# A change to a kernel

A Trainium2 kernel in Tile. Each change is traced through the code before it is run; then its result is given, and at the end why.

## The inputs

From the reference program:

~~~python
D_MODEL = 1024
BATCH = 1
SEQ = 512
DEPTH = 2
N_MIXERS = 2
N_CONV_LAYERS = (DEPTH + 1) // 2
N_MLA_LAYERS = DEPTH // 2
N_DENSE_LAYERS = (DEPTH + 1) // 2
N_MOE_LAYERS = DEPTH // 2
CONV_WIDTH = 3
N_HEADS = 8
QK_NOPE_DIM = 128
QK_ROPE_DIM = 64
QK_HEAD_DIM = QK_NOPE_DIM + QK_ROPE_DIM
V_HEAD_DIM = 128
Q_LORA_RANK = 384
KV_LORA_RANK = 256
ROPE_THETA = 10000.0
Q_BLOCK = 128
D_FF_DENSE = 2816
N_EXPERTS = 8
TOP_K = 2
D_FF_EXPERT = 2048
EPS = 1e-6
kernel_name = "hybrid_shortconv_mla_moe_trunk"
_drawn_inputs = setup_inputs
def setup_inputs(seed: int = 0) -> dict:
    key = jax.random.key(seed)
    ks = jax.random.split(key, 24)
    f32 = jnp.float32
    res_scale = (2 * DEPTH) ** -0.5
    def w(k, shape, fan_in, extra=1.0):
        return jax.random.normal(k, shape, f32) * (fan_in ** -0.5) * extra
    def gain(k, shape):
        return 1.0 + 0.02 * jax.random.normal(k, shape, f32)
    x = jax.random.normal(ks[0], (BATCH, SEQ, D_MODEL), f32)
    start = jax.random.randint(ks[1], (BATCH, 1), 0, 4096, dtype=jnp.int32)
    positions = (start + jnp.arange(SEQ, dtype=jnp.int32)[None, :]).astype(jnp.int32)
    return {
        "x": x,
        "positions": positions,
        "norm_mix": gain(ks[2], (DEPTH, D_MODEL)),
        "norm_ffn": gain(ks[3], (DEPTH, D_MODEL)),
        "conv_w_in": w(ks[4], (N_CONV_LAYERS, D_MODEL, 3 * D_MODEL), D_MODEL),
        "conv_w": w(ks[5], (N_CONV_LAYERS, CONV_WIDTH, D_MODEL), CONV_WIDTH),
        "conv_w_out": w(ks[6], (N_CONV_LAYERS, D_MODEL, D_MODEL), D_MODEL, res_scale),
        "mla_w_down": w(ks[7], (N_MLA_LAYERS, D_MODEL, Q_LORA_RANK + KV_LORA_RANK + QK_ROPE_DIM), D_MODEL),
        "mla_q_a_norm": gain(ks[8], (N_MLA_LAYERS, Q_LORA_RANK)),
        "mla_kv_a_norm": gain(ks[9], (N_MLA_LAYERS, KV_LORA_RANK)),
        "mla_w_uq": w(ks[10], (N_MLA_LAYERS, Q_LORA_RANK, N_HEADS * QK_HEAD_DIM), Q_LORA_RANK),
        "mla_w_ukv": w(ks[11], (N_MLA_LAYERS, KV_LORA_RANK, N_HEADS * (QK_NOPE_DIM + V_HEAD_DIM)), KV_LORA_RANK),
        "mla_q_norm": gain(ks[12], (N_MLA_LAYERS, QK_HEAD_DIM)),
        "mla_k_norm": gain(ks[13], (N_MLA_LAYERS, QK_HEAD_DIM)),
        "mla_w_o": w(ks[14], (N_MLA_LAYERS, N_HEADS * V_HEAD_DIM, D_MODEL), N_HEADS * V_HEAD_DIM, res_scale),
        "ffn_w_gate": w(ks[15], (N_DENSE_LAYERS, D_MODEL, D_FF_DENSE), D_MODEL),
        "ffn_w_up": w(ks[16], (N_DENSE_LAYERS, D_MODEL, D_FF_DENSE), D_MODEL),
        "ffn_w_down": w(ks[17], (N_DENSE_LAYERS, D_FF_DENSE, D_MODEL), D_FF_DENSE, res_scale),
        "moe_router": w(ks[18], (N_MOE_LAYERS, D_MODEL, N_EXPERTS), D_MODEL),
        "moe_w_gate": w(ks[19], (N_MOE_LAYERS, N_EXPERTS, D_MODEL, D_FF_EXPERT), D_MODEL),
        "moe_w_up": w(ks[20], (N_MOE_LAYERS, N_EXPERTS, D_MODEL, D_FF_EXPERT), D_MODEL),
        "moe_w_down": w(ks[21], (N_MOE_LAYERS, N_EXPERTS, D_FF_EXPERT, D_MODEL), D_FF_EXPERT, res_scale),
    }
def setup_inputs(seed=0):
    import zlib
    import numpy as np
    out = dict(_drawn_inputs(seed))
    spreads = {}
    factors = {'norm_ffn': 2.747,
     'mla_q_a_norm': 8.0,
     'mla_kv_a_norm': 7.525,
     'mla_q_norm': 8.0,
     'mla_k_norm': 8.0}
    for name, (base, spread) in spreads.items():
        noise = np.random.default_rng([zlib.crc32(name.encode()), seed]).standard_normal(out[name].shape)
        drawn = base * np.exp(spread * noise) if base else spread * noise
        out[name] = __import__('jax').numpy.asarray(drawn.astype(out[name].dtype))
    for name, factor in factors.items():
        out[name] = (out[name] * factor).astype(out[name].dtype)
    return out
~~~

## The kernel

This version passes the check below. Parts that the changes do not touch are left out, as marked.

~~~python
import math
from contextlib import ExitStack
from functools import partial
from itertools import chain
import concourse.bass as bass
import concourse.tile as tile
from concourse import mybir
from concourse.bass import ds
from concourse._compat import with_exitstack
F32 = mybir.dt.float32
F32R = mybir.dt.float32r
BF16 = mybir.dt.bfloat16
# ... lines 13 to 15 left out
AX = mybir.AxisListType
PSUM = bass.MemoryType.PSUM
DRAM = bass.MemoryType.DRAM
P = 128
T = 512
D = 1024
NB = D // P
TB = T // P
EPS = 1e-6
H = 8
NE = 8
CAP = 152
# ... lines 28 to 30 left out
CW = 2176
# ... lines 32 to 36 left out
V_QN = 61
V_KN = 62
NV = 63
class Stream:
    def __init__(self, nc, raw_pool, pool, chunks, ahead, raws):
# ... lines 42 to 45 left out
        self.raw, self.hi, self.lo = {}, {}, {}
# ... lines 47 to 64 left out
    def split_hi(self):
# ... lines 66 to 68 left out
        hi = self.pool.tile([P, wt], F32R, name="w_hi", tag="w_hi", bufs=self.ahead + 1)
        self.nc.scalar.copy(hi[:, :w], self.raw[k][:, :w])
        self.hi[k] = hi
        self.n_split += 1
    def split_lo(self):
# ... lines 74 to 76 left out
        lo = self.pool.tile([P, wt], lo_dt, name="w_lo", tag="w_lo", bufs=self.ahead + 1)
        self.nc.vector.tensor_tensor(lo[:, :w], self.raw.pop(k)[:, :w], self.hi[k][:, :w].bitcast(F32), ALU.subtract)
        self.lo[k] = lo
        self.n_lo += 1
    def split(self, parts=None):
# ... lines 82 to 86 left out
        raw = self.raw.pop(k)
        hi = self.hi[k] = self.pool.tile([P, CW], F32R, name="w_hi", tag="w_hi", bufs=self.ahead + 1)
        lo = self.lo[k] = self.pool.tile([P, CW], F32R, name="w_lo", tag="w_lo", bufs=self.ahead + 1)
# ... lines 90 to 92 left out
        for n in parts:
            s = slice(a, a + n)
            self.nc.scalar.copy(hi[:, s], raw[:, s])
            self.nc.vector.tensor_tensor(lo[:, s], raw[:, s], hi[:, s].bitcast(F32), ALU.subtract)
            a += n
            yield
    def chunk(self):
        self.k += 1
        if self.manual:
            return self.hi[self.k], self.lo[self.k]
        while self.n_split < min(self.k + self.ahead + 1, self.limit):
            while self.n_raw < min(self.n_split + self.raws, self.raw_limit):
                list(self.load())
            list(self.split())
        self.hi.pop(self.k - 1, None)
        self.lo.pop(self.k - 1, None)
        return self.hi[self.k], self.lo[self.k]
    def block(self):
# ... lines 111 to 115 left out
        return self.hi[self.k][:, s], self.lo[self.k][:, s]
# ... lines 117 to 122 left out
def hybrid_trunk_kernel(ctx, tc, xT_in, pos_in, vecs_in, rope_g, invf_in, ident_in, cst_in, info_in, dslot_in, gain_in,
# ... lines 124 to 127 left out
    tt = nc.vector.tensor_tensor
    ts = nc.vector.tensor_scalar
    stt = nc.vector.scalar_tensor_tensor
    cpool = ctx.enter_context(tc.tile_pool(name="cpool", bufs=1))
# ... lines 132 to 135 left out
    for n in ("h0", "h1", "h2", "o0", "h3", "o1", "o2", "o3"):
        i = int(n[1])
        chunks.append((w_hp[i], 2176, F32R) if n[0] == "h" else (w_o[i], 2048, F32R))
# ... lines 139 to 144 left out
    xT = right(ctx, "xtpool").tile([P, NB, T], F32, name="xT")
# ... lines 146 to 152 left out
    for kb in range(NB):
        next(first)
        if kb == 0:
            nc.sync.dma_start(vec, vecs_in)
        if kb == 5:
            next(first)
        nc.sync.dma_start(xT[:, kb, :], xT_in[:, kb, :])
    list(first)
# ... lines 161 to 174 left out
    def constants(pool):
# ... lines 176 to 190 left out
        tt(rt, rt, vec[:, V_FFN1:V_FFN1 + NB][:, :, None].to_broadcast([P, NB, NE]), ALU.mult)
# ... lines 192 to 206 left out
    def col(i):
        return vec[:, i:i + 1]
# ... lines 209 to 216 left out
    def rsqrt(out_t, m, tmp):
# ... lines 218 to 221 left out
        ts(tmp, tmp, -0.5, 1.5, op0=ALU.mult, op1=ALU.add)
# ... lines 223 to 229 left out
    def sumsq(acc, kb, src, pool):
        if kb == 0:
            act(acc, src, AF.Square)
        else:
            sq = pool.tile([P, T], F32, name="sq", tag="sq")
            act(sq, src, AF.Square)
            tt(acc, acc, sq, ALU.add)
    def split_x(xs, kb, g, pool):
        xh, xl, acc = xs
        act(xh[:, kb, :], xT[:, kb, :], AF.Copy, scale=col(g + kb))
        stt(xl[:, kb, :], xT[:, kb, :], col(g + kb), xh[:, kb, :].bitcast(F32), op0=ALU.mult, op1=ALU.subtract)
        sumsq(acc, kb, xT[:, kb, :], pool)
    def tok_sums(ps, acc):
        for tb in range(TB):
# ... lines 244 to 246 left out
    with tc.tile_pool(name="dn", bufs=1) as dn, tc.tile_pool(name="dt", bufs=2) as dt, \
            tc.tile_pool(name="dps", bufs=8, space=PSUM) as dps:
        def psum():
            return dps.tile([P, T], F32, name="ps", tag="ps")
        def norm_bcast(acc):
            ps = psum()
            mm(ps, ones, acc, start=True, stop=True)
            m = dt.tile([P, T], F32, name="t1")
            ts(m, ps, 1.0 / D, EPS, op0=ALU.mult, op1=ALU.add)
# ... lines 256 to 262 left out
        ps = psum()
# ... lines 264 to 266 left out
        rows0 = [psum() for _ in range(3)]
        first = chain(ws.split(parts[0]), ws.split(parts[1]))
        ws.manual = True
        for kb in range(NB):
            next(first)
            if kb == 5:
                next(first)
# ... lines 274 to 276 left out
        list(first)
# ... lines 278 to 284 left out
        for i in range(NB):
            pc, pu, pb = rows0 if i == 0 else [psum() for _ in range(3)]
            if i:
                row3(pc, NB, xs[0], xs[1])
                row3(pu, NB, xs[0], xs[1])
                row3(pb, NB, xs[0], xs[1])
            if i == 0:
                r = norm_bcast(xs[2])
                r2 = dn.tile([P, T], F32, name="r2")
                tt(r2, r, r, ALU.mult)
            c = dt.tile([P, T], F32, name="t1")
            tt(c, pc, r2, ALU.mult)
            vp = vpad[i % 2]
            tt(vp[:, 2:], pu, c, ALU.mult)
            y = dt.tile([P, T], F32, name="t2")
            act(y, vp[:, 0:T], AF.Copy, scale=col(V_CONV + i))
            stt(y, vp[:, 1:T + 1], col(V_CONV + 8 + i), y, op0=ALU.mult, op1=ALU.add)
            stt(y, vp[:, 2:T + 2], col(V_CONV + 16 + i), y, op0=ALU.mult, op1=ALU.add)
            b = dt.tile([P, T], F32, name="t1")
            tt(b, pb, r, ALU.mult)
            tt(y, y, b, ALU.mult)
            nc.scalar.copy(gh[:, i, :], y)
            tt(gl[:, i, :], y, gh[:, i, :].bitcast(F32), ALU.subtract)
            if i == 1:
                tables = rope_tables(tc, rope_pool, dt, pos_in, invf_in, rope_g)
                constants(dt)
        xs = new_xs()
        for fo in range(NB):
            ps = psum()
            row3(ps, NB, gh, gl)
            tt(xT[:, fo, :], ps, xT[:, fo, :], ALU.add)
            split_x(xs, fo, V_FFN0, dt)
        for half in range(2):
            ah = dn.tile([P, 11, T], F32R, name="ah")
            al = dn.tile([P, 11, T], F32R, name="al")
            for f in range(11):
                pg, pu = psum(), psum()
                row3(pg, NB, xs[0], xs[1])
                row3(pu, NB, xs[0], xs[1])
                if half == 0 and f == 0:
                    r = norm_bcast(xs[2])
                g = dt.tile([P, T], F32, name="t1")
                tt(g, pg, r, ALU.mult)
                act(g, g, AF.Silu)
                u = dt.tile([P, T], F32, name="t2")
                tt(u, pu, r, ALU.mult)
                tt(u, u, g, ALU.mult)
                nc.scalar.copy(ah[:, f, :], u)
                tt(al[:, f, :], u, ah[:, f, :].bitcast(F32), ALU.subtract)
            if half == 1:
                xs = new_xs()
            for fo in range(NB):
                ps = psum()
                row3(ps, 11, ah, al)
                tt(xT[:, fo, :], ps, xT[:, fo, :], ALU.add)
                if half == 1:
                    split_x(xs, fo, V_MIX1, dt)
    man = ExitStack()
    man.enter_context(tc.manual_schedule())
    ws.manual = True
    list(ws.load())
    mctx = ExitStack()
    mp = mctx.enter_context(tc.tile_pool(name="mp", bufs=1))
    mps = mctx.enter_context(tc.tile_pool(name="mps", bufs=8, space=PSUM))
    mt = mctx.enter_context(tc.tile_pool(name="mt", bufs=2))
    m1ctx = ExitStack()
    m1 = m1ctx.enter_context(tc.tile_pool(name="m1", bufs=1))
    def psum():
        return mps.tile([P, T], F32, name="ps", tag="ps")
    def small(shape, name, bufs=2):
        return spool.tile([P] + shape, F32, name=name, tag=f"s_{name}", bufs=bufs)
    def bc(ap, shape):
        return ap[:, :, None].to_broadcast(shape)
    def split_ps(hi, lo, ps, g=None):
        if g is None:
            nc.scalar.copy(hi, ps)
            tt(lo, ps, hi.bitcast(F32), ALU.subtract)
        else:
            act(hi, ps, AF.Copy, scale=g)
            stt(lo, ps, g, hi.bitcast(F32), op0=ALU.mult, op1=ALU.subtract)
# ... lines 365 to 379 stand in the diff
    m = cpool.tile([P, 12], F32, name="m12")
    rs = cpool.tile([P, 12], F32, name="rs12")
    r1sq = cpool.tile([P, 4], F32, name="r1sq")
    ssr = cpool.tile([P, 4], F32, name="ssr")
    sc2 = cpool.tile([P, 8], F32, name="sc2")
    r1, s_cq, s_ckv = rs[:, 0:4], rs[:, 4:8], rs[:, 8:12]
    def down_mm():
# ... lines 387 to 392 stand in the diff
        if i in (0, 3):
            act(acc_kv if i else acc_q, ps, AF.Square)
        else:
            acc = acc_q if i < 3 else acc_kv
            sq = mt.tile([P, T], F32, name="sq", tag="p", bufs=3)
            act(sq, ps, AF.Square)
            tt(acc, acc, sq, ALU.add)
        stt(cl[:, i, :], ps, col(g), ch[:, i, :].bitcast(F32), op0=ALU.mult, op1=ALU.subtract)
    def token_scale(c, acc, n):
        ps = psum()
        tok_sums(ps[:, 0:4], acc)
        mc = m[:, c:c + 4]
        if c:
            tt(mc, ps[:, 0:4], r1sq, ALU.mult)
            ts(mc, mc, 1.0 / n, EPS, op0=ALU.mult, op1=ALU.add)
        else:
            ts(mc, ps[:, 0:4], 1.0 / n, EPS, op0=ALU.mult, op1=ALU.add)
        rsqrt_s(rs[:, c:c + 4], mc)
        if c:
            tt(rs[:, c:c + 4], rs[:, c:c + 4], r1, ALU.mult)
        else:
            tt(r1sq, r1, r1, ALU.mult)
    def rope(dst, src, nh, which):
        t = [tables[:, which, i, :, None, :].to_broadcast([P, TB, nh, 32]) for i in range(4)]
        a = mt.tile([P, TB, nh, 32], F32, name="ra", tag=f"ra{nh}", bufs=1)
        b = mt.tile([P, TB, nh, 32], F32, name="rb2", tag=f"rb{nh}", bufs=1)
        x1, x2 = src[:, :, :, 0:32], src[:, :, :, 32:64]
        tt(a, x1, t[0], ALU.mult)
        tt(b, x2, t[1], ALU.mult)
        tt(dst[:, :, :, 0:32], a, b, ALU.subtract)
        tt(a, x2, t[2], ALU.mult)
        tt(b, x1, t[3], ALU.mult)
        tt(dst[:, :, :, 32:64], a, b, ALU.add)
    b8 = [P, TB, 2]
    class Pair:
        def __init__(s, hp):
            s.hp = hp
            s.n_h, s.n_o = (0, 1, 2, 4)[hp], (3, 5, 6, 7)[hp]
            s.qT, s.kT = {}, {}
        def begin(s):
            s.q_sb = mp.tile([P, TB, 2, 192], F32, name="q_sb")
            s.k_sb = mp.tile([P, TB, 2, P], F32, name="k_sb")
            s.v = [mt.tile([P, TB, 2, P], F32R, name=n) for n in ("vh", "vl")]
            s.ssq, s.ssk = small([TB, 2], "ssq"), small([TB, 2], "ssk")
        def arenas(s):
# ... lines 438 to 462 stand in the diff
            ps = psum()[:, 0:384]
            for kc in range(3):
                w_s = slice(kc * 384, (kc + 1) * 384)
# ... lines 466 to 471 stand in the diff
                act(junk, ps[:, h * 192:(h + 1) * 192], AF.Square, accum_out=s.ssq[:, tb, h:h + 1])
        def k_scales(s):
            s_k, a_k = small([TB, 2], "s_k"), small([TB, 2], "a_k")
            ssk = s.ssk
            tt(ssk, ssk, bc(sc2[:, 4:8], b8), ALU.mult)
            tt(ssk, ssk, bc(ssr, b8), ALU.add)
# ... lines 478 to 491 stand in the diff
        def q_scales(s):
# ... lines 493 to 518 stand in the diff
            rp = slice(64 * h, 64 * h + 64)
            ps = psum()
            i = 0
            for a, b in ((0, 0), (0, 1), (1, 0)):
                mm(ps[:, 0:n], s.qT[h][a][:, q_s], s.kT[h][b][:, 0:n], start=i == 0, stop=False)
                i += 1
# ... lines 525 to 537 stand in the diff
            ts(s.p[:, 0:n], s.p[:, 0:n], s.rsum, None, op0=ALU.mult)
            return s.p
        def probs(s, qb, p):
            if qb == 0:
                s.pt = [mp.tile([P, TB, T], F32R, name=n) for n in ("pth", "ptl")]
            n = (qb + 1) * P
            q_s = slice(qb * P, n)
# ... lines 545 to 552 stand in the diff
            for kb in range(TB):
                k_s = slice(kb * P, T)
# ... lines 555 to 561 stand in the diff
                b_s = slice((2 * fo + h) * P, (2 * fo + h + 1) * P)
                mm(ps, wh[:, b_s], s.o[0][:, h, :], start=h == 0, stop=False)
                mm(ps, wh[:, b_s], s.o[1][:, h, :], start=False, stop=False)
                mm(ps, wl[:, b_s], s.o[0][:, h, :], start=False, stop=h == 1)
# ... lines 566 to 634 stand in the diff
        def put(i, *fs):
            f[i].extend(fs)
        kv, q = [[partial(g, tb) for tb in range(TB)] for g in (nxt.kv, nxt.q)] if nxt else (None, None)
        o = [partial(prv.out_row, fo) for fo in range(NB)] if prv else None
# ... lines 639 to 653 stand in the diff
            put(2, q[1], nxt.k_scales, q[2], o[0])
            put(3, q[3], o[1], nxt.q_rope, o[2])
            put(4, nxt.tr_kr, nxt.q_scales, partial(nxt.tr_k, 0), o[3])
            put(5, partial(nxt.tr_q, 0), nxt.tr_qr, o[4])
            put(6, o[5], o[6])
            put(7, o[7])
        else:
            put(2, o[0])
            put(3, o[1], o[2])
# ... lines 663 to 699 stand in the diff
    mraw = ctx.enter_context(tc.tile_pool(name="mraw", bufs=1, reuse_waits="tile"))
    wmoe = ctx.enter_context(tc.tile_pool(name="wmoe", bufs=1, reuse_waits="tile"))
    fp = ctx.enter_context(tc.tile_pool(name="fp", bufs=2, reuse_waits="tile"))
    octx, pctx = ExitStack(), ExitStack()
    ot = octx.enter_context(tc.tile_pool(name="ot", bufs=2, reuse_waits="tile"))
    ips = ctx.enter_context(tc.tile_pool(name="ips", bufs=1, space=PSUM, reuse_waits="tile"))
    lps = pctx.enter_context(tc.tile_pool(name="lps", bufs=1, space=PSUM, reuse_waits="tile"))
    ops = pctx.enter_context(tc.tile_pool(name="ops", bufs=5, space=PSUM, reuse_waits="tile"))
    plt = lps.tile([P, T], F32, name="plt")
    misc = lps.tile([P, T], F32, name="misc")
    pl = misc[:, 0:64].rearrange("p (t k e) -> p t k e", t=TB, k=2)
    pss = misc[:, 64:64 + TB]
    pc = misc[:, 72:112].rearrange("p (t e) -> p t e", e=NE)
    ws.k, ws.raw_pool, ws.raws, ws.raw_limit = n_dense - 1, mraw, 5, len(chunks)
    ws.raw_0, ws.raws2 = n_dense, 1
    for _ in range(5):
        list(ws.load())
    split = {}
    def logits(fo):
        xh, xl = split.pop(fo)
        mm(plt[0:2 * NE, :], rhl[:, fo, :], xh, start=fo == 0, stop=False)
        mm(plt[0:NE, :], rhl[:, fo, 0:NE], xl, start=False, stop=fo == NB - 1)
    for fo in range(NB):
        ps = ops.tile([P, T], F32, name="ps", tag="ps")
        pairs[3].out_mm(ps, fo)
        if fo >= 2:
            logits(fo - 2)
        tt(xT[:, fo, :], ps, xT[:, fo, :], ALU.add)
        xh = ot.tile([P, T], F32R, name="xhr", bufs=3)
        xl = ot.tile([P, T], F32R, name="xlr", bufs=3)
        nc.scalar.copy(xh, xT[:, fo, :])
        if fo > 0:
            pxh, pxl = split[fo - 1]
            tt(pxl, xT[:, fo - 1, :], pxh.bitcast(F32), ALU.subtract)
        split[fo] = xh, xl
        sq = acc if fo == 0 else ot.tile([P, T], F32, name="sq", tag="sq")
        act(sq, xT[:, fo, :], AF.Square)
        if 0 < fo < NB - 1:
            nc.gpsimd.tensor_tensor(acc, acc, sq, ALU.add)
    tt(xl, xT[:, NB - 1, :], xh.bitcast(F32), ALU.subtract)
    tr = [[None, quarter(part, 1)] for part in "hl"]
    hps = []
    def rows_mm(i):
        hf, tb = divmod(i, TB)
        ps = ops.tile([P, T], F32, name="ps", tag="ps")
        hps.append(ps)
        for j in range(4):
            nc.tensor.transpose(ps[:, j * P:(j + 1) * P], xT[:, hf * 4 + j, tb * P:(tb + 1) * P], ident)
    def rows_ev(i):
        hf, tb = divmod(i, TB)
        hi, lo = tr[0][hf][:, tb, :], tr[1][hf][:, tb, :]
        act(hi, hps[i], AF.Copy, scale=r3[:, tb:tb + 1])
        stt(lo, hps[i], r3[:, tb:tb + 1], hi.bitcast(F32), op0=ALU.mult, op1=ALU.subtract)
    for i in range(4):
        rows_mm(i)
    logits(NB - 2)
    logits(NB - 1)
    rows_mm(4)
    lgt = ot.tile([2 * NE, T], F32, name="lgt", bufs=1)
    nc.scalar.copy(lgt, plt[0:2 * NE, :])
    tt(acc, acc, sq, ALU.add)
    for tb in range(TB):
        nc.tensor.transpose(misc[:, tb * 2 * NE:(tb + 1) * 2 * NE], lgt[:, tb * P:(tb + 1) * P],
                            ident[0:2 * NE, 0:2 * NE])
    for tb in range(TB):
        t_s = slice(tb * P, (tb + 1) * P)
        mm(pss[:, tb:tb + 1], acc[:, t_s], ones[:, 0:1], start=tb == 0, stop=tb == TB - 1)
    octx.close()
    wctx.close()
    gctx = ExitStack()
    gpool = right(gctx, "gpool")
    gain = gpool.tile([P, D], F32, name="gain")
    nc.gpsimd.dma_start(gain, gain_in)
    class Expert:
        def __init__(s, block_row, slot):
            s.block_row, s.slot = block_row, slot
        def select(s, e, eng):
            s.oh = fp.tile([P, TB, CAP], BF16, name="oh", bufs=1)
            for tb in range(TB):
                eng.tensor_scalar(s.oh[:, tb, :], iota, pos[:, tb, e:e + 1], None, op0=ALU.is_equal)
# ... lines 780 to 787 left out
        def place(s, pv):
            idf = fp.tile([HC, 2, 2], F32, name="idf", bufs=2)
            s.ids = fp.tile([HC, 2, 2], I32, name="ids", bufs=2)
            nc.vector.tensor_reduce(idf[:, :, 0], pv[:, 0, :, 0:2], axis=AX.X, op=ALU.add)
            tt(idf[:, :, 1], pv[:, 0, :, 2], dslot, ALU.mult)
            tt(idf[:, :, 1], idf[:, :, 0], idf[:, :, 1], ALU.subtract)
            tt(idf[:, :, 1], idf[:, :, 1], dslot, ALU.add)
            nc.vector.tensor_copy(s.ids, idf)
            s.src = lambda hf: s.ids[:, hf, 0:1]
            s.dst = lambda hf: s.ids[:, hf, 1:2]
            s.gate = fp.tile([HC, 2], F32, name="gate", bufs=3)
            nc.vector.tensor_reduce(s.gate, pv[:, 1, :, 0:3], axis=AX.X, op=ALU.add)
            s.gate_ap = lambda hf: s.gate[:, hf:hf + 1]
        def gather(s):
            s.xr = late[0].tile([HC, 2, D], F32, name="xr")
            for hf in range(2):
                nc.gpsimd.indirect_dma_start(
                    out=s.xr[:, hf, :], out_offset=None, in_=hrow,
                    in_offset=bass.IndirectOffsetOnAxis(ap=s.src(hf), axis=0))
        def hold(s):
            s.xe, s.xb = xe2[:, :, s.slot], xb2[:, :, s.slot]
        def load_mm(s, g):
# ... lines 810 to 813 left out
            s.pv = ps[:, 0:(f1 - f0) * CAP].rearrange("p (f s) -> p f s", s=CAP)
            for f in range(f0, f1):
                for hf in range(2):
                    nc.tensor.transpose(s.pv[:, f - f0, hf * HC:(hf + 1) * HC],
                                        s.xr[:, hf, f * P:(f + 1) * P], ident[0:HC, 0:HC])
        def load_ev(s, g):
            f0, f1 = ((0, 3), (3, 6), (6, 8))[g]
            nc.scalar.copy(s.xe[:, f0:f1, 0, :], s.pv)
            nc.scalar.copy(s.xb[:, f0:f1, :], s.pv)
            tt(s.xe[:, f0:f1, 1, :], s.pv, s.xe[:, f0:f1, 0, :].bitcast(F32), ALU.subtract)
        def row(s, ps, hl, n, x2, xb, flip, late=()):
            order = [k for k in range(n) if k not in late]
            for kcs in (order, list(late)):
# ... lines 827 to 842 left out
        def hidden_add(s):
            s.p2 = ep2.tile([P, 2, CAP], F32, name="p2")
            nc.scalar.copy(s.p2, s.ps[:, :, CAP:2 * CAP])
            tt(s.p2, s.ps[:, :, 0:CAP], s.p2, ALU.add)
# ... lines 847 to 854 left out
        def down_mm(s, fo, flip):
            if fo == 0:
                s.y = late[0].tile([P, NB, CAP], F32, name="y")
            if fo % 2 == 0:
                s.ps = gps.tile([P, 2, T], F32, name="gu", tag="gu")
            s.row([s.ps[:, fo % 2]], [s.block_row(NF)], NF, s.ae, s.ab, flip, (NF - 1,) if fo == 0 else ())
        def down_add(s, fo):
            p2 = ep2.tile([P, 2, CAP], F32, name="p2")
            nc.scalar.copy(p2, s.ps[:, :, CAP:2 * CAP])
            tt(s.y[:, fo - 1:fo + 1, :], s.ps[:, :, 0:CAP], p2, ALU.add)
# ... lines 865 to 871 left out
        def store_ev(s, g):
            hf, q = divmod(g, 2)
            act(s.yt[:, hf, q * T:(q + 1) * T], s.tp[0:HC, :], AF.Copy, scale=s.gate_ap(hf))
            if q == 1:
                nc.gpsimd.indirect_dma_start(
                    out=out, out_offset=bass.IndirectOffsetOnAxis(ap=s.dst(hf), axis=0),
                    in_=s.yt[:, hf, :], in_offset=None, compute_op=ALU.add)
# ... lines 879 to 882 left out
    list(ws.load())
# ... lines 884 to 905 left out
    nc.vector.tensor_reduce(lg, pl.rearrange("p t k e -> p t e k"), axis=AX.X, op=ALU.add)
    a = lg[:, :, None, :].to_broadcast(sh4)
    b = lg[:, :, :, None].to_broadcast(sh4)
# ... lines 909 to 913 left out
    tt(eq, eq, low[:, None, :, :].to_broadcast(sh4), ALU.mult)
    ts(m4, pss, 1.0 / D, EPS, op0=ALU.mult, op1=ALU.add)
    rsqrt_s(r3, m4)
    tt(cmp, cmp, eq, ALU.add)
    rank = cpool.tile(sh3, F32, name="rank")
    nc.vector.tensor_reduce(rank, cmp, axis=AX.X, op=ALU.add)
    ts(sel_b, rank, 2.0, None, op0=ALU.is_lt)
    mm(pc, tri, sel, start=True, stop=False)
    for tb in range(TB):
        mm(pc[:, tb + 1:, :], ones_b, sel[:, tb:tb + 1, :].to_broadcast([P, TB - tb, NE]), start=False, stop=tb == TB - 1)
    mx = ot1([P, TB], "mx4")
    nc.vector.tensor_reduce(mx, lg, axis=AX.X, op=ALU.max)
    pos = cpool.tile(sh3, F32, name="pos")
    stt(pos, pc[:, 0:TB, :], 1.0, sel_b, op0=ALU.add, op1=ALU.mult)
# ... lines 928 to 931 left out
    for tb in range(TB):
# ... lines 933 to 943 left out
    for f in range(NB):
        ps = ops.tile([P, T], F32, name="ps", tag="ps")
        pv = ps[:, 0:2 * CAP].rearrange("p (e s) -> p e s", e=2)
        for part in range(2):
            for tb in range(TB):
                mm(pv, tr[part][f // 4][:, tb, (f % 4) * P:(f % 4 + 1) * P], oh2[:, tb],
                   start=part == 0 and tb == 0, stop=part == 1 and tb == TB - 1)
        g = col(V_FFN1 + f)
        act(xe2[:, f, :, 0, :], pv, AF.Copy, scale=g)
        act(xb2[:, f], pv, AF.Copy, scale=g)
        stt(xe2[:, f, :, 1, :], pv, g, xe2[:, f, :, 0, :].bitcast(F32), op0=ALU.mult, op1=ALU.subtract)
# ... lines 955 to 958 left out
    tt(lg, lg, bc(mx, sh3), ALU.subtract)
    tt(lg, lg, bc(r3, sh3), ALU.mult)
    act(lg, lg, AF.Exp)
# ... lines 962 to 964 left out
    nc.vector.tensor_reduce(gs, gts, axis=AX.X, op=ALU.add)
# ... lines 966 to 979 left out
    def base_mm(g):
        tb, hf = divmod(g, 2)
        base[g] = tps.tile([P, T], F32, name="tp", tag="tp")
        for i in range(4):
            nc.tensor.transpose(base[g][:, i * P:(i + 1) * P], xT[:, hf * 4 + i, tb * P:(tb + 1) * P], ident)
    def base_ev(g):
        tb, hf = divmod(g, 2)
# ... lines 987 to 989 left out
    def hrow_piece(tb):
        hs = gpool.tile([P, D], F32, name="hs")
        for hf in range(2):
            h = hs[:, hf * T:(hf + 1) * T]
            hi, lo = [t[hf][:, tb, :].bitcast(F32) for t in tr]
            nc.gpsimd.tensor_tensor(h, hi, lo, ALU.add)
# ... lines 996 to 998 left out
    for e in range(NE):
        x, nxt, prv = ex[e], ex[e + 1] if e + 1 < NE else None, ex[e - 1] if e else None
        for c in range(24):
            k = 24 * e + c
            storing = prv and 1 <= c <= 4
            loading = nxt and e > 0 and c in (17, 19, 21)
# ... lines 1005 to 1007 left out
            if loading:
                nxt.load_mm((c - 17) // 2)
# ... lines 1010 to 1019 left out
            else:
                x.down_mm(c - NF, 0)
# ... lines 1022 to 1025 left out
            if loading:
                nxt.load_ev((c - 17) // 2)
# ... lines 1028 to 1033 left out
            if ws.n_raw <= last_k:
                list(ws.load())
            if c < NF - 1:
                x.hidden_gate()
            if e == 0:
                if c == 2:
                    x.find(0)
                    nxt.select(1, nc.gpsimd)
                if c in (2, 4, 6, 8):
                    hrow_piece(c // 2 - 1)
                if c == 9:
                    nxt.find(1)
                if c == 12:
                    gctx.close()
                    xctx.close()
                    late.append(right(ctx, "late"))
            elif nxt and c == 3:
                nxt.select(e + 1, nc.gpsimd)
            elif nxt and c == 6:
                nxt.find(e + 1)
                nxt.gather()
# ... lines 1055 to 1057 left out
    ts(nx[:, 0:NE], cnt, float(CAP), None, op0=ALU.is_gt)
    for i in range(2, -(-T // CAP)):
        ts(nx2, cnt, float(i * CAP), None, op0=ALU.is_gt)
        tt(nx[:, 0:NE], nx[:, 0:NE], nx2, ALU.add)
    nc.vector.tensor_reduce(nx[:, NE:], nx[:, 0:NE], axis=AX.X, op=ALU.max)
# ... lines 1063 to 1069 left out
    with tc.For_i(0, any_extra, 3):
# ... lines 1071 to 1077 left out
        tt(slot, pos, ebase[:, None, :].to_broadcast(sh3), ALU.add)
        idxf = ep.tile([P, TB, 2], F32, name="idxf", bufs=1)
        for k in range(2):
            w = ep.tile(sh3, F32, name="selk", bufs=1)
            stt(w, rank, float(k), slot, op0=ALU.is_equal, op1=ALU.mult)
            nc.vector.tensor_reduce(idxf[:, :, k], w, axis=AX.X, op=ALU.add)
        idx = ep.tile([P, TB, 2], I32, name="idx", bufs=1)
        nc.vector.tensor_copy(idx, idxf)
        for tb in range(TB):
            for k in range(2):
                nc.gpsimd.indirect_dma_start(
                    out=tab, out_offset=bass.IndirectOffsetOnAxis(ap=idx[:, tb, k:k + 1], axis=0),
                    in_=pay[:, tb, :], in_offset=None)
        with tc.For_i(0, NE, 1) as e:
            n_chunk = nc.values_load(extra[0:1, ds(e, 1)], min_val=0, max_val=3)
            with tc.For_i(0, n_chunk, 1) as i:
# ... lines 1094 to 1102 left out
                x.src, x.dst = (lambda hf: tx[:, hf, 0:1]), (lambda hf: tx[:, hf, 1:2])
# ... lines 1104 to 1113 left out
                for fo in range(NB):
                    x.down_mm(fo, 0)
                    if fo % 2:
                        x.down_add(fo)
# ... lines 1118 to 1120 left out
def rope_tables(tc, cpool, mt, pos_in, invf_in, rope_g):
    nc = tc.nc
    act = nc.scalar.activation
    tt = nc.vector.tensor_tensor
    ts = nc.vector.tensor_scalar
# ... lines 1126 to 1137 left out
    tt(ang, posf[:, :, None].to_broadcast(sh), invf[:, None, :].to_broadcast(sh), ALU.mult)
    magic = 1.5 * 2.0 ** 23
    ts(k, ang, 1.0 / (2.0 * math.pi), magic, op0=ALU.mult, op1=ALU.add)
    ts(k, k, -magic, None, op0=ALU.add)
    rest = 2.0 * math.pi
    for i in range(6):
# ... lines 1144 to 1146 left out
        stt(ang, k, -piece, ang, op0=ALU.mult, op1=ALU.add)
    lim = 3.1415925
    ts(ang, ang, lim, -lim, op0=ALU.min, op1=ALU.max)
# ... lines 1150 to 1152 left out
    act(cos, ang, AF.Sin, scale=0.5)
    tt(cos, cos, cos, ALU.mult)
    ts(cos, cos, -2.0, 1.0, op0=ALU.mult, op1=ALU.add)
    tab = cpool.tile([P, 2, 4, TB, 32], F32, name="ropetab")
    for w in range(2):
        g1 = rg[:, w * 64:w * 64 + 32][:, None, :].to_broadcast(sh)
        g2 = rg[:, w * 64 + 32:w * 64 + 64][:, None, :].to_broadcast(sh)
# ... lines 1160 to 1164 left out
def _host(inp):
# ... lines 1166 to 1177 left out
    xT = np.ascontiguousarray(x.T.reshape(NB, P, T).transpose(1, 0, 2))
# ... lines 1179 to 1194 left out
    for h in range(2):
        s = slice(11 * h, 11 * h + 11)
        ff.append(np.stack([g[s], u[s]], 1).reshape(-1, P, P))
        ff.append(d[:, s].reshape(-1, P, P))
# ... lines 1199 to 1228 left out
    return dict(xT_in=xT, pos_in=pos, vecs_in=vecs, rope_g=rope_g, invf_in=invf, ident_in=ident, cst_in=cst, info_in=info, dslot_in=dslot, gain_in=gain,
# ... lines 1230 to 1246 left out
~~~

## The check

Each version is built for the chip and then run in the instruction-level simulator with its race detector on. The run must end, and the outputs must be finite and agree with the reference within bounds. A version can fail by a data race, a semaphore race, a deadlock, NaN or inf, wrong values, a read of memory that it has not written, or a refusal by the build. The simulator fills memory that was never written with NaN and refuses most reads of bytes that still belong to an earlier tile. Tile gives a tile its slot at its first write; tiles of one tag take their slots in the order in which the code first writes them, while other ready work may be reordered; a deadlock over slots is found when the kernel is built.

## Change 1, to the kernel above

~~~diff
--- before.py
+++ after.py
@@ -365,15 +365,23 @@
     def split_next(n=4):
         g = ws.split([ws.chunks[ws.n_split][1] // n] * n)
         def step(i):
-            next(g)
-            if i == n - 1:
+            if i < n:
+                next(g)
+            else:
                 list(g)
                 if ws.n_raw < ws.raw_limit:
                     list(ws.load())
-        return [partial(step, i) for i in range(n)]
-    def run(fs):
+        return [partial(step, i) for i in range(n + 1)]
+    pending = []
+    def flush():
+        while pending:
+            pending.pop(0)()
+    def run(*fs):
         for f in fs:
-            f()
+            ev = f()
+            flush()
+            if ev:
+                pending.append(ev)
     ch = mp.tile([P, 5, T], F32R, name="ch")
     cl = mp.tile([P, 5, T], F32R, name="cl")
     acc_q = m1.tile([P, T], F32, name="acc_q")
@@ -387,6 +395,9 @@
         ps = psum()
         row3(ps, NB, xs[0], xs[1])
         return ps
+    def down(i):
+        ps = down_mm()
+        return lambda: down_ev(i, ps)
     def down_ev(i, ps):
         g = V_QA + i
         act(ch[:, i, :], ps, AF.Copy, scale=col(g))
@@ -438,25 +449,23 @@
             s.o = [t[:, 2 * (s.hp % 2):2 * (s.hp % 2) + 2, :] for t in o_ar]
             s.qr = [t[:, s.hp % 2, :] for t in qk_ar]
             s.kr = [t[:, 2 + s.hp % 2, :] for t in qk_ar]
-        def kv_mm(s, tb):
+        def kv(s, tb):
             wh, wl = ws.hi[NA + s.n_h], ws.lo[NA + s.n_h]
             t_s = slice(tb * P, (tb + 1) * P)
-            ps = s.ps = psum()
+            ps = psum()
             for kc in range(2):
                 w_s = slice(1152 + kc * 512, 1152 + (kc + 1) * 512)
                 mm(ps, ch[:, 3 + kc, t_s], wh[:, w_s], start=kc == 0, stop=False)
                 mm(ps, ch[:, 3 + kc, t_s], wl[:, w_s], start=False, stop=False)
                 mm(ps, cl[:, 3 + kc, t_s], wh[:, w_s], start=False, stop=kc == 1)
-        def kv_ev(s, tb):
-            pv = s.ps.rearrange("p (h k d) -> p h k d", h=2, k=2)
+            return lambda: s.kv_ev(tb, ps)
+        def kv_ev(s, tb, ps):
+            pv = ps.rearrange("p (h k d) -> p h k d", h=2, k=2)
             nc.scalar.copy(s.k_sb[:, tb], pv[:, :, 0, :])
             for h in range(2):
                 junk = mt.tile([P, 192], F32, name="junk", bufs=1)
                 act(junk[:, 0:P], pv[:, h, 0, :], AF.Square, accum_out=s.ssk[:, tb, h:h + 1])
             split_ps(s.v[0][:, tb], s.v[1][:, tb], pv[:, :, 1, :], s_ckv[:, tb:tb + 1])
-        def kv(s, tb):
-            s.kv_mm(tb)
-            s.kv_ev(tb)
         def q(s, tb):
             wh, wl = ws.hi[NA + s.n_h], ws.lo[NA + s.n_h]
             t_s = slice(tb * P, (tb + 1) * P)
@@ -466,6 +475,8 @@
                 mm(ps, ch[:, kc, t_s], wh[:, w_s], start=kc == 0, stop=False)
                 mm(ps, ch[:, kc, t_s], wl[:, w_s], start=False, stop=False)
                 mm(ps, cl[:, kc, t_s], wh[:, w_s], start=False, stop=kc == 2)
+            return lambda: s.q_ev(tb, ps)
+        def q_ev(s, tb, ps):
             nc.scalar.copy(s.q_sb[:, tb], ps.rearrange("p (h d) -> p h d", h=2))
             for h in range(2):
                 junk = mt.tile([P, 192], F32, name="junk", bufs=1)
@@ -478,14 +489,14 @@
             ts(ssk, ssk, 1.0 / 192, EPS, op0=ALU.mult, op1=ALU.add)
             rsqrt_s(s_k, ssk)
             nc.gpsimd.tensor_tensor(a_k, s_k, bc(s_ckv, b8), ALU.mult)
+            for h in range(2):
+                nc.gpsimd.tensor_tensor(s.k_sb[:, :, h, :], s.k_sb[:, :, h, :],
+                                        a_k[:, :, h:h + 1].to_broadcast([P, TB, P]), ALU.mult)
             nc.gpsimd.tensor_tensor(s_k, s_k, bc(r1, b8), ALU.mult)
             s.krh = mp.tile([P, TB, 2, 64], F32, name="krh")
             for h in range(2):
                 nc.gpsimd.tensor_tensor(s.krh[:, :, h, :], kr[:, :, 0, :],
                                         s_k[:, :, h:h + 1].to_broadcast([P, TB, 64]), ALU.mult)
-            for h in range(2):
-                nc.gpsimd.tensor_tensor(s.k_sb[:, :, h, :], s.k_sb[:, :, h, :],
-                                        a_k[:, :, h:h + 1].to_broadcast([P, TB, P]), ALU.mult)
         def q_rope(s):
             s.qro = mp.tile([P, TB, 2, 64], F32, name="qro")
             rope(s.qro, s.q_sb[:, :, :, 128:192], 2, 0)
@@ -493,26 +504,25 @@
             s_q = small([TB, 2], "s_q")
             ssq = s.ssq
             tt(ssq, ssq, bc(sc2[:, 0:4], b8), ALU.mult)
-            ts(ssq, ssq, 1.0 / 192, EPS, op0=ALU.mult, op1=ALU.add)
+            ts(ssq, ssq, 192 * EPS, None, op0=ALU.add)
             rsqrt_s(s_q, ssq)
             nc.gpsimd.tensor_tensor(s_q, s_q, bc(s_cq, b8), ALU.mult)
-            ts(s_q, s_q, 192.0 ** -0.5, None, op0=ALU.mult)
             s.s_q = s_q
         def transposed(s, dst, src, g=None):
             ps = psum()
             for tb in range(TB):
                 nc.tensor.transpose(ps[:, tb * P:(tb + 1) * P], src(tb), ident)
-            split_ps(dst[0], dst[1], ps, g)
+            return lambda: split_ps(dst[0], dst[1], ps, g)
         def tr_kr(s):
-            s.transposed(s.kr, lambda tb: s.krh[:, tb])
+            return s.transposed(s.kr, lambda tb: s.krh[:, tb])
         def tr_qr(s):
-            s.transposed(s.qr, lambda tb: s.qro[:, tb])
+            return s.transposed(s.qr, lambda tb: s.qro[:, tb])
         def tr_k(s, h):
             s.kT[h] = [mt.tile([P, T], F32R, name=n) for n in ("kTh", "kTl")]
-            s.transposed(s.kT[h], lambda tb: s.k_sb[:, tb, h, :], col(V_KN))
+            return s.transposed(s.kT[h], lambda tb: s.k_sb[:, tb, h, :], col(V_KN))
         def tr_q(s, h):
             s.qT[h] = [mt.tile([P, T], F32R, name=n) for n in ("qTh", "qTl")]
-            s.transposed(s.qT[h], lambda tb: s.q_sb[:, tb, h, 0:P], col(V_QN))
+            return s.transposed(s.qT[h], lambda tb: s.q_sb[:, tb, h, 0:P], col(V_QN))
         def scores(s, h, qb):
             n = (qb + 1) * P
             q_s = slice(qb * P, n)
@@ -525,13 +535,16 @@
             for a, b in ((0, 0), (0, 1), (1, 0)):
                 mm(ps[:, 0:n], s.qr[a][rp, q_s], s.kr[b][rp, 0:n], start=False, stop=False)
             mm(ps[:, q_s], ident_b, mask_b, start=False, stop=True)
+            return lambda: s.softmax(h, qb, ps[:, 0:n])
+        def softmax(s, h, qb, ps):
+            n = (qb + 1) * P
             mx = small([1], "mx", 4)
-            nc.vector.tensor_reduce(mx, ps[:, 0:n], axis=AX.X, op=ALU.max)
+            nc.vector.tensor_reduce(mx, ps, axis=AX.X, op=ALU.max)
             sq_ap = s.s_q[:, qb, h:h + 1]
             ts(mx, mx, sq_ap, -1.0, op0=ALU.mult, op1=ALU.mult)
             p = s.p = mt.tile([P, T], F32, name="p", bufs=3)
             s.rsum = small([1], "rsum", 4)
-            act(p[:, 0:n], ps[:, 0:n], AF.Exp, bias=mx, scale=sq_ap, accum_out=s.rsum)
+            act(p[:, 0:n], ps, AF.Exp, bias=mx, scale=sq_ap, accum_out=s.rsum)
         def scale(s, qb):
             n = (qb + 1) * P
             nc.vector.reciprocal(s.rsum, s.rsum)
@@ -545,8 +558,8 @@
             pt = psum()
             for kb in range(qb + 1):
                 nc.tensor.transpose(pt[:, kb * P:(kb + 1) * P], p[:, kb * P:(kb + 1) * P], ident)
-            split_ps(s.pt[0][:, 0:qb + 1, q_s], s.pt[1][:, 0:qb + 1, q_s],
-                     pt[:, 0:n].rearrange("p (k q) -> p k q", q=P))
+            hi, lo = [t[:, 0:qb + 1, q_s] for t in s.pt]
+            return lambda: split_ps(hi, lo, pt[:, 0:n].rearrange("p (k q) -> p k q", q=P))
         def values(s, h):
             ps = psum()
             vh, vl = s.v
@@ -555,7 +568,7 @@
                 mm(ps[:, k_s], vh[:, kb, h, :], s.pt[0][:, kb, k_s], start=kb == 0, stop=False)
                 mm(ps[:, k_s], vh[:, kb, h, :], s.pt[1][:, kb, k_s], start=False, stop=False)
                 mm(ps[:, k_s], vl[:, kb, h, :], s.pt[0][:, kb, k_s], start=False, stop=kb == TB - 1)
-            split_ps(s.o[0][:, h, :], s.o[1][:, h, :], ps)
+            return lambda: split_ps(s.o[0][:, h, :], s.o[1][:, h, :], ps)
         def out_mm(s, ps, fo):
             wh, wl = ws.hi[NA + s.n_o], ws.lo[NA + s.n_o]
             for h in range(2):
@@ -566,69 +579,51 @@
         def out_row(s, fo):
             ps = psum()
             s.out_mm(ps, fo)
-            tt(xT[:, fo, :], ps, xT[:, fo, :], ALU.add)
+            return lambda: tt(xT[:, fo, :], ps, xT[:, fo, :], ALU.add)
     pairs = [Pair(hp) for hp in range(4)]
     p0, p1 = pairs[0:2]
-    run(split_next())
+    run(*split_next())
     ps = down_mm()
     kr_raw = mt.tile([P, T], F32, name="kr_raw", tag="p", bufs=3)
     nc.scalar.copy(kr_raw, ps)
-    ps = down_mm()
+    ev = down(3)
     token_scale(0, xs[2], D)
     acc_kv = xpool.tile([P, T], F32, name="acc")
     pst = psum()
     kr_t = m1.tile([P, TB, 64], F32, name="kr_t")
     for tb in range(TB):
         nc.tensor.transpose(pst[:, tb * 64:(tb + 1) * 64], kr_raw[0:64, tb * P:(tb + 1) * P], ident[0:64, 0:64])
-    down_ev(3, ps)
+    ev()
     nc.vector.tensor_copy(kr_t, pst[:, 0:256].rearrange("p (t d) -> p t d", t=TB))
-    run(split_next())
-    ps = down_mm()
+    run(*split_next())
+    ev = down(4)
     kr = mp.tile([P, TB, 1, 64], F32, name="kr")
     rope(kr, kr_t[:, :, None, :], 1, 1)
     for tb in range(TB):
         junk = mt.tile([P, 192], F32, name="junk", bufs=1)
         act(junk[:, 0:64], kr_t[:, tb, :], AF.Square, accum_out=ssr[:, tb:tb + 1])
     tt(ssr, ssr, r1sq, ALU.mult)
-    down_ev(4, ps)
-    ps = down_mm()
+    ev()
+    ev = down(0)
     token_scale(8, acc_kv, 256)
     tt(sc2[:, 4:8], s_ckv, s_ckv, ALU.mult)
-    down_ev(0, ps)
-    run(split_next())
+    ev()
+    run(*split_next())
     p0.begin()
-    ps = down_mm()
-    down_ev(1, ps)
-    p0.kv(0)
-    p0.kv(1)
-    ps = down_mm()
-    down_ev(2, ps)
-    p0.kv(2)
-    p0.kv(3)
-    p0.k_scales()
+    run(partial(down, 1), partial(p0.kv, 0), partial(p0.kv, 1), partial(down, 2), partial(p0.kv, 2), partial(p0.kv, 3))
+    flush()
+    token_scale(4, acc_q, 384)
+    tt(sc2[:, 0:4], s_cq, s_cq, ALU.mult)
     o_ar = [quarter(part, 0) for part in "hl"]
     qk_ar = [quarter(part, 1) for part in "hl"]
     for p in pairs:
         p.arenas()
     w = split_next()
-    for tb in range(TB):
-        p0.q(tb)
-        if tb == 0:
-            token_scale(4, acc_q, 384)
-            tt(sc2[:, 0:4], s_cq, s_cq, ALU.mult)
-        w[tb]()
+    run(p0.k_scales, partial(p0.q, 0), w[0], partial(p0.q, 1), w[1], partial(p0.q, 2), w[2], partial(p0.tr_k, 0), w[3],
+        partial(p0.q, 3), w[4], partial(p0.tr_k, 1), p0.tr_kr)
     m1ctx.close()
-    p0.tr_kr()
-    p0.tr_k(0)
-    p0.tr_k(1)
-    p0.q_rope()
-    p0.tr_q(0)
-    p0.q_scales()
     p1.begin()
-    p1.kv(0)
-    p0.tr_qr()
-    p1.kv(1)
-    p0.tr_q(1)
+    run(partial(p0.tr_q, 0), p0.q_rope, partial(p1.kv, 0), p0.q_scales, partial(p1.kv, 1), partial(p0.tr_q, 1), p0.tr_qr)
     def fills(hp):
         cur, nxt, prv = pairs[hp], pairs[hp + 1] if hp < 3 else None, pairs[hp - 1] if hp else None
         f = [[] for _ in range(8)]
@@ -639,15 +634,13 @@
         if hp:
             put(0, partial(cur.tr_k, 1), partial(cur.tr_q, 1))
         if hp == 0:
-            w = split_next()
             put(0, kv[2], kv[3])
-            put(1, q[0], w[0], nxt.k_scales)
-            put(2, q[1], w[1])
-            put(3, q[2], w[2], w[3])
-            put(4, q[3], nxt.q_rope, nxt.tr_kr)
-            put(5, nxt.q_scales, partial(nxt.tr_k, 0))
-            put(6, partial(nxt.tr_q, 0))
-            put(7, nxt.tr_qr)
+            put(1, q[0], nxt.k_scales)
+            put(2, q[1])
+            put(3, q[2])
+            put(4, q[3], nxt.q_rope, partial(nxt.tr_k, 0))
+            put(5, nxt.q_scales, nxt.tr_kr)
+            put(6, partial(nxt.tr_q, 0), nxt.tr_qr)
         elif nxt:
             put(0, nxt.begin, kv[0], kv[1])
             put(1, kv[2], kv[3], q[0])
@@ -663,37 +656,44 @@
             put(4, o[3])
             put(5, o[4])
             put(6, o[5])
-            put(7, o[6])
         return f
-    split_at = {(0, 4): 2, (0, 5): 2, (1, 4): 2, (1, 5): 2, (2, 0): 2, (2, 1): 2,
-                (2, 4): 2, (2, 5): 2, (3, 0): 2, (3, 1): 2}
-    held, todo = None, []
+    def weights(hp, i):
+        if hp == 0:
+            return [4, 5] if i == 0 else []
+        return []
+    split_at = {(0, 1): 1, (0, 2): 2, (0, 3): 2, (0, 5): 2, (0, 6): 2, (0, 7): 1, (1, 4): 2, (1, 5): 2, (1, 6): 1,
+                (2, 0): 2, (2, 1): 3, (2, 4): 2, (2, 5): 2, (2, 6): 1, (3, 0): 2, (3, 1): 3}
+    last, todo = None, []
     for j in range(4 * 8):
         hp, i = divmod(j, 8)
         h, qb = divmod(i, 4)
         pr = pairs[hp]
         if i == 0:
             f = fills(hp)
-        pr.scores(h, qb)
-        if j > 4 and qb == 1:
-            done[0].values(done[1])
-        fs = list(f[i])
-        if fs:
-            fs.pop(0)()
-        p = pr.scale(qb)
-        if held:
-            held()
-        held = partial(pr.probs, qb, p)
+            flush()
+        ev = pr.scores(h, qb)
+        flush()
+        if last:
+            p = last[0].scale(last[1])
+        pending.append(ev)
+        flush()
+        fs = f[i]
+        if qb == 1 and j > 4:
+            run(partial(done[0].values, done[1]))
+        run(*fs[:1])
+        if last:
+            run(partial(last[0].probs, last[1], p))
+        last = pr, qb
         if qb == 3:
             done = pr, h
         for n in range(split_at.get((hp, i), 0)):
             if not todo:
                 todo = split_next()
             todo.pop(0)()
-        run(fs)
-    held()
-    pairs[2].out_row(7)
-    pairs[3].values(1)
+        run(*fs[1:])
+    run(partial(pairs[2].out_row, 6), partial(pr.probs, 3, pr.scale(3)), partial(pairs[2].out_row, 7))
+    run(partial(pr.values, 1))
+    flush()
     acc = xpool.tile([P, T], F32, name="acc")
     mctx.close()
     rctx.close()
~~~

### Trace

1. The hunks, in order.
 - `split_next` returns n+1 steps. The last one only ends the generator and loads.
 - `run` takes varargs and defers each returned evacuation through `pending`, by one call.
 - `down(i)` returns the evacuation; `kv` and `q` split into matmul and `kv_ev`/`q_ev`, with `ps` in a closure.
 - `k_scales` scales `k_sb` before `krh`.
 - `q_scales` folds 192^-0.5 into the epsilon.
 - `transposed`, `scores`, `probs`, `values` and `out_row` return closures.
 - The prologue, `fills`, `split_at` and the main loop are reordered. `weights` is never called.

2. Weight split count. Before: three `run(split_next())`, one `w` in the q loop, one `w` in `fills(0)`, and `split_at` summing to 20 steps, which is five chunks of 4. Total 10. After: three, then `w[0]`..`w[4]`, then `split_at` with 5-step chunks: (0,1..3)=1+2+2, (0,5..7)=2+2+1, (1,4..6)=5, (2,0..1)=5, (2,4..6)=5, (3,0..1)=5. That is six, total 10. No chunk is dropped or split twice.

3. Is each chunk split before its reader? `p0.kv` reads index `NA+0` right after the third split, so that one is h0. `w` is then h1, all five steps written before `p1.kv(0)`. h2 ends at (0,3), first read at hp=1, i=0. o0 ends at (0,7), first read by `o[0]` at hp=1, i=2. h3 ends at (1,6), read at hp=2, i=0. o1 ends at (2,1), read at (2,2). o2 ends at (2,6), read at (3,2). o3 ends at (3,1), read by the final `out_mm`. Each write comes first.

4. Can a split take a slot whose reader comes later? The value of `ahead` is on a left-out line, so take the tightest case, two slots. h2 replaces h0: `p0.q(3)` is earlier. o0 replaces h1: `p1.q(3)` runs as `fs[:1]` at (0,4), and o0 starts at (0,5). h3 replaces h2: `q[3]` at (1,3), start (1,4). o1 replaces o0: `o[7]` at (1,7), start (2,0). o2 replaces h3: (2,3), then (2,4). o3 replaces o1: (2,7), then (3,0). h1 replaces the last down chunk: `down(2)` was issued in the previous `run`. All clear.

5. Prologue. `ev()`, the evacuation of `down(3)`, is called after `acc_kv` is assigned, so the closure finds the name, and its write to the `acc` tag follows `token_scale(0, xs[2])`. In `run(down 1, kv 0, kv 1, down 2, kv 2, kv 3)`, each evacuation is flushed after the next matmul, then `flush()` empties the list. `token_scale(4, acc_q)` therefore follows `down_ev(2)`, the last add into `acc_q`, and `k_scales` sees all four `ssk` columns and all of `k_sb`.

6. `m1ctx.close()` comes with the `tr_kr` evacuation still pending. Does that touch `m1`? It reads a PSUM tile and writes `s.kr`, a view of `qk_ar`. `acc_q` and `kr_t` are in `m1`, and their last reads (`token_scale(4)`, the `ssr` squares) are already written.

7. `q_rope` after the last `q`. For p0, `q(3)` is flushed by `w[4]`. For p1, `q[3]` is `fs[:1]` at (0,4), and `run(partial(last[0].probs, ...))` flushes it before `run(*fs[1:])` reaches `q_rope`. In hp 1 and 2, `q[3]` leads `put(3)` and the same `probs` call flushes it ahead of `q_rope`. At (1,2), `k_scales` needs `kv[3]`'s evacuation; `q[0]` at (1,1) already flushed it.

8. Main loop, j=0: `last` is None, so no scale. `pending.append(ev); flush()` writes softmax 0. j=1: `scores`, flush, `scale(0)` on `s.p`, and only then softmax 1, which rebinds `s.p` and `s.rsum`. So `scale` works on the old tile, and `p` is held for `probs`. j=5: `values(p0, 0)` is issued before `probs(qb=0)` makes the new `pt` (bufs=1); the probabilities of qb 3 were transposed at j=4 and their evacuation flushed by `scores` at j=5 at the latest. j=31 and the end: `pr.scale(3)` is evaluated while the argument list is built; `probs` evacuates after the `out_row(7)` matmuls, before `values(1)`. The order holds.

9. Tag `vh` has two slots in `mt`. At j=8, `p2.kv_ev(0)` writes a third `vh`, while `p0.values(1)` is issued only at j=9. Can ACT stall and PE wait on it? ACT waits at that write for `p0.values(1)`. PE still has to do `kv(1)`, scores of j=9, then values. Values needs `pt`, whose last evacuation is flushed at `tr_q(1)`, ahead of `kv_ev(0)` on ACT. PSUM tiles open during the stall: kv 0, kv 1, scores 9, values: 4 of 8. Scores 9 reads `qT[0]`, `kT[0]`, evacuated in hp 0. PE thus reaches values without ACT, and the slot is freed. j=16 and 17 repeat this, with the two split steps of (2,0) issued ahead of the stall. No cycle.

10. Other two-slot tags. `p1.kT[0]` (third) is written at j=4 or 5 and replaces `p0.kT[0]`, last read by scores at j=3. `p1.qT[0]` at j=6 likewise. `kT[1]`, `qT[1]` of p1 at j=8 replace tiles last read at j=7. p2's `s_q` at (1,4) replaces p0's, last read by softmax 7, which is flushed within j=7. `q_sb`, `k_sb`, `krh`, `qro` (one slot): p1's first `q_ev` follows p0's `tr_q(1)`; p2's `kv_ev` at j=8 follows `p1.tr_k(1)`; `p2.q_rope` at (1,3) follows `p1.tr_qr` at (0,6). The scores of j=8 read `qr` written by `tr_qr` at (0,6) and flushed.

11. Values. (ssq·s²/192+EPS)^-0.5 · 192^-0.5 equals (ssq·s²+192·EPS)^-0.5, so `q_scales` is unchanged in exact arithmetic. The body of `rsqrt_s` is left out. In `k_scales`, `a_k` is formed before `s_k` is multiplied by `r1`, as before, so moving the `k_sb` scaling up changes no factor.

12. Output rows. In hp 3, o0..o5 are issued in the loop and 6 and 7 after it; each of the eight is added once. `p3.values(0)` at j=29 overwrites the `o_ar` half of p1, whose rows ended in hp 2. GpSimd operands stay in SBUF, as the Trainium skill requires of an engine without PSUM access: `k_sb`, `a_k`, `s_k`, `krh`.

13. Weighing. No place yields a read ahead of its write or a wait cycle. The riskiest access is the evacuation of `kv(0)` into the third `vh` while `values` is still to come; it is closed by the `probs` evacuation being flushed at `tr_q(1)`, with four of eight PSUM tiles in use. The forecast is that the check passes.

Verdict before the run: it passes the check (chance of passing: 87 in 100).

### Result

The version passed the check.

## Why change 1 passed

A near version read memory that it had not written, or went out of bounds:

~~~text
RuntimeError: Attempt to read data for sbuf tensor xh1_3772 (id: 351) accessed memory that's potentially conflicting with
  - xh1_3066 (line 225, id: 278)
~~~

From that version to this one:

~~~diff
--- before.py
+++ after.py
@@ -641,6 +641,5 @@
             put(4, q[3], nxt.q_rope, partial(nxt.tr_k, 0))
             put(5, nxt.q_scales, nxt.tr_kr)
-            put(6, partial(nxt.tr_q, 0))
-            put(7, nxt.tr_qr)
+            put(6, partial(nxt.tr_q, 0), nxt.tr_qr)
         elif nxt:
             put(0, nxt.begin, kv[0], kv[1])
@@ -672,4 +671,5 @@
         if i == 0:
             f = fills(hp)
+            flush()
         ev = pr.scores(h, qb)
         flush()
~~~

The riskiest place is the entry to the main loop. The last prologue call, `run(partial(p0.tr_q, 0), ..., partial(p0.tr_q, 1), p0.tr_qr)`, returns with one closure still in `pending`: the evacuation of `p0.tr_qr`, the only writer of p0's `s.qr`. At j=0, `pr.scores(h, qb)` reads `s.qr[a][rp, q_s]`. The `flush()` under `if i == 0:` issues that evacuation first, so the read follows its write.

The near version lacks that `flush()`; its first one stands after `ev = pr.scores(h, qb)`, so the matmuls are written ahead of the split into `s.qr`. Its message fits: `xh1_3772` is likely the "h" tile of `qk_ar` (`quarter(part, 1)`), and `xh1_3066` likely the `xs` tile that held those bytes. The naming lines are left out, and the message does not name the instruction.

The rule comes from the check: the simulator refuses most reads of bytes that still belong to an earlier tile. In straight code like this, a dependency that Tile draws itself can make a read wait only for a write that the code has already issued.

At j=8 the same `flush()` issues only the pending `probs` evacuation; `p1.tr_qr` is already flushed by then.

On a chip. No chip run of this version is shown, and a pass in the simulator leaves that open.

The trace in hindsight. The forecast was right, but the trace missed the place that decides. Step 8 starts j=0 with "`last` is None, so no scale" and does not list what `pending` holds on entry: the `p0.tr_qr` evacuation, closed only by the `flush()` under `if i == 0:`. Step 10 checks `qr` for j=8, not for j=0. Step 13 ranks the third `vh` as the riskiest access, while the near version broke at `s.qr`. The counts hold on recount: ten weight chunks before and after, six of them from `split_at`, six output rows in the last pair's loop and two after it. Step 4 took two slots because `ahead` is left out; step 11 left `rsqrt_s` unread. The pass settles both for the simulator.

To carry over. When evacuations become closures deferred by one call, list what is still pending at each boundary between two drivers, such as prologue to loop, and check that it is flushed before the first read of what it writes.
